# A change to a kernel

A Trainium2 kernel in raw Bass. Each change is traced through the code before it is run; then its result is given, and at the end why.

## The inputs

From the reference program:

~~~python
D_MODEL = 1024
BATCH = 1
SEQ = 512
DEPTH = 2
GRID_W = 64
CTX_LEN = 256
MLA_HEADS = 8
QK_NOPE = 64
QK_ROPE = 32
V_HEAD = 64
Q_LORA = 384
KV_LORA = 256
AXIS_ROPE = QK_ROPE // 2
ROPE_BASE = 10000.0
Q_BLOCK = 128
FNET_GROUPS = 4
FNET_GROUP_W = 64
FNET_W = FNET_GROUPS * FNET_GROUP_W
HYENA_W = 256
HYENA_CONV = 3
FILTER_EMB = 33
FILTER_ORDER = 64
DECAY_TARGET = 1e-2
FAST_DECAY_PCT = 0.3
SLOW_DECAY_PCT = 1.5
MLA_W = MLA_HEADS * V_HEAD
MIX_W = MLA_W + FNET_W + HYENA_W
OFF_Q = 0
OFF_KV = OFF_Q + Q_LORA
OFF_KR = OFF_KV + KV_LORA
OFF_F = OFF_KR + QK_ROPE
OFF_H = OFF_F + FNET_W
IN_W = OFF_H + 3 * HYENA_W
D_FF = 4 * D_MODEL
N_MOD = 6
EPS = 1e-6
N_MIXERS = 2
N_A_LAYERS = (DEPTH + 1) // 2
N_B_LAYERS = DEPTH // 2
HG_EXPAND = 128
HG_HEADS = D_MODEL // HG_EXPAND
HG_KDIM = HG_EXPAND
HG_VDIM = D_MODEL // HG_HEADS
HG_CHUNK = 32
ATT_HEAD_DIM = 128
ATT_HEADS = D_MODEL // ATT_HEAD_DIM
DILATED_GROUPS = ((128, 1), (512, 4), (2048, 16))
ROPE_THETA = 500000.0
def setup_inputs(seed=0):
    out = dict(first_inputs(seed))
    for name, value in second_inputs(seed + 1).items():
        if name != "x":
            out[name + "_2"] = value
    return out
def setup_inputs(seed=0):
    import zlib
    import numpy as np
    out = dict(_drawn_inputs(seed))
    spreads = {}
    factors = {'ctx': 3.389,
     'norm1_g': 2.864,
     'q_norm_g': 8.0,
     'kv_norm_g': 7.142,
     'hy_conv_b': 8.0,
     'hy_b1': 8.0,
     'hy_freq': 8.0,
     'hy_b2': 8.0}
    for name, (base, spread) in spreads.items():
        noise = np.random.default_rng([zlib.crc32(name.encode()), seed]).standard_normal(out[name].shape)
        drawn = base * np.exp(spread * noise) if base else spread * noise
        out[name] = jnp.asarray(drawn.astype(out[name].dtype))
    for name, factor in factors.items():
        out[name] = (out[name] * factor).astype(out[name].dtype)
    return out
~~~

## The kernel

This version passes the check below. Parts that the changes do not touch are left out, as marked.

~~~python
import itertools
import math
from contextlib import ExitStack, contextmanager
import numpy as np
import concourse.bass as bass
from concourse import mybir
F32 = mybir.dt.float32
F32R = mybir.dt.float32r
I32 = mybir.dt.int32
ALU = mybir.AluOpType
ACT = mybir.ActivationFunctionType
AX = mybir.AxisListType.X
P = 128
D = 1024
KD = D // P
LX, LC = 512, 256
T = LX + LC
X_COLS, C_COLS = (0, LX), (LX, T)
DEPTH = 2
EPS = 1e-6
HEADS, NOPE, ROPE, VDIM = 8, 64, 32, 64
# ... lines 22 to 36 left out
HALVES = ((0, LX // 2), (LX // 2, LX))
# ... lines 38 to 48 left out
    def __init__(self, nc, name, step=1):
        self.sem = nc.alloc_semaphore(name)
        self.step, self.start, self.sent = step, 0, 0
        self.turn = None
# ... lines 53 to 56 left out
    def at(self, n):
        value = (self.start + n) * self.step
        return value if self.turn is None else value + self.turn[0] * (self.turn[1] * self.step)
# ... lines 60 to 89 left out
        self.acc = signal("acc", "accumulated")
# ... lines 91 to 132 left out
        before = list(self.named)
# ... lines 134 to 142 left out
        before = {s: s.start for s in self.all()}
# ... lines 144 to 156 left out
class Split:
    def __init__(self, ctx, nc, name, shape):
        self.hi = ctx.enter_context(nc.sbuf_tensor(name + "_hi", shape, F32R))
        self.lo = ctx.enter_context(nc.sbuf_tensor(name + "_lo", shape, F32R))
        self.parts = (self.hi, self.lo)
class SplitAt:
    def __init__(self, nc, name, shape, at):
        size = 4 * shape[1] * shape[2]
        self.hi = nc.alloc_sbuf_tensor_at(name + "_hi", shape, F32R, offset=at)
        self.lo = nc.alloc_sbuf_tensor_at(name + "_lo", shape, F32R, offset=at + size)
        self.parts = (self.hi, self.lo)
class Side:
    def __init__(self, w, s, c0, n, bias):
        self.w, self.s, self.c0, self.n, self.bias = w, s, c0, n, bias
class Unit:
    def __init__(self, src, kt, n, jobs):
        self.src, self.kt, self.n, self.jobs = src, kt, n, jobs
# ... lines 174 to 180 left out
class Job:
    def __init__(self, w, a, acts, kt, m, n, engine, evac, kind="keep", hidden=None, dst=None, needs=(),
                 after=(), weights_first=True, square=None, where=None, make=None, taken=None, unit=None,
                 ready=None):
        self.where = where
        self.unit, self.ready = unit, ready or {}
        self.make, self.taken = make, taken
        self.w, self.a, self.acts, self.kt, self.m, self.n = w, a, acts, kt, m, n
# ... lines 189 to 194 stand in the diff
BEFORE = -2
def weave(main, sides):
    ahead = [[next(side, None), side] for side in sides]
    for at in itertools.chain((BEFORE,), main):
        for s in ahead:
            while s[0] is not None and s[0] <= at:
                s[0] = next(s[1], None)
    for s in ahead:
        while s[0] is not None:
            s[0] = next(s[1], None)
class Thread:
    def tensor(self, pe):
        yield from ()
    def scalar(self, act):
        yield from ()
    def vector(self, dve):
        yield from ()
# ... lines 212 to 215 left out
class Region:
    def __init__(self, S, M, slots, banks):
        self.S, self.M, self.slots, self.banks = S, M, slots, banks
        self.jobs, self.units, self.sides, self.taken = [], [], [], {}
        self.landed, self.loaded = [0] * RING, M.loaded
        M.loaded = 0
        self.held, self.slot_turn = {}, -1
        self.group_of = {}
        self.count = {"act": 0, "dve": 0}
        self.halved, self.n_wide, self.n_sums, self.last_sums = {}, 0, 0, None
        self.n_split = self.n_square = self.turn = self.norms = self.norm_batches = self.posts = self.blocks_split = 0
# ... lines 227 to 271 left out
        jobs[0].ready = needs[0]
# ... lines 273 to 278 left out
        S, M = self.S, self.M
# ... lines 280 to 287 left out
    def products(self, pe, j, k0, k1, base, share, cols=None, ready=None):
        S, M = self.S, self.M
        first = cols is None or cols[0] == 0
# ... lines 291 to 296 left out
        acc = M.ps[0:j.m, j.bank, lo:hi]
# ... lines 298 to 300 left out
        else:
            parts = [j.unit.place(t) for t in j.unit.slot]
        for k in range(k0, 0 if j.make else k1):
            for sig, n in (j.ready if ready is None else ready).get(k, ()):
                pe.wait_ge(sig.sem, sig.at(n))
# ... lines 306 to 334 left out
    def scratch(self, j):
        if j.n == LX:
            return self.M.sq[:, :, :].rearrange("p a n -> p (a n)").rearrange("p (c n) -> p c n", c=3)
        return self.M.sq[:, j.sum_nth % 2, :].rearrange("p (c n) -> p c n", c=3)
    def square_sums(self, act, j):
        S = self.S
        y, _, g, acc, fresh = j.sums
        source = self.M.ps[0:j.m, j.bank, 0:j.n] if j.engine == "act" else y
        if j.engine == "dve":
            act.wait_ge(S.by_dve.sem, S.by_dve.at(j.nth))
        if not fresh:
            both = j.n < LX and j.sum_before.n < LX
            if j.sum_nth > both:
                act.wait_ge(S["sums_added"].sem, S["sums_added"].at(j.sum_nth - both))
        dst = acc if fresh else self.scratch(j)
# ... lines 350 to 383 stand in the diff
        dve.tensor_tensor(acc[:, parts, :], acc[:, parts, :], self.scratch(j)[:, parts, :], ALU.add)\
            .then_inc(*S["sums_added"].one)
    def gpsimd(self, pool):
        S, M = self.S, self.M
        for j in self.jobs:
            if j.by_pool:
                n = j.n
                for done, added, nth, dst, i in ((S.sq_act, S.sq_add, j.square_nth, j.square[1], 0),
                                                 (S["wide_act"], S["wide_add"], j.wide_nth, j.wide[1], 1)):
# ... lines 393 to 400 stand in the diff
        landed = S.weights[u % RING]
        act.wait_ge(landed.sem, landed.at(unit.landed))
        if unit.former:
            act.wait_ge(S.acc.sem, S.acc.at(self.freed(u) + 1))
        act.activation(unit.place(unit.slot[0]), unit.place(M.ring[:, u % RING, :]), ACT.Copy).then_inc(*S.w_hi.one)
    def scalar(self, act):
        S, M = self.S, self.M
# ... lines 408 to 413 left out
        for j in self.jobs:
            m, n = j.split_nth, j.n
            if j.engine == "act" and not j.sums:
# ... lines 417 to 420 left out
                if j.kind == "relu2":
# ... lines 422 to 426 left out
                    act.activation(v2, v, ACT.Square).then_inc(*S.value.one)
                    act.wait_ge(S.value.sem, S.value.at(m + 1))
                    act.activation(j.dst(j.hidden.hi), v2, ACT.Copy).then_inc(*S.hi.one)
                else:
                    j.evac(act, acc).then_inc(*S.by_act.one)
            elif j.kind == "times":
                act.wait_ge(S.by_dve.sem, S.by_dve.at(j.nth))
                act.activation(j.dst(j.hidden.hi), M.v[:, m % 2, 0:n], ACT.Copy).then_inc(*S.hi.one)
            if j.square:
                src, dst, fresh = j.square
                act.wait_ge(S.by_dve.sem, S.by_dve.at(j.nth))
                if not fresh:
                    if j.square_nth:
                        act.wait_ge(S.sq_add.sem, S.sq_add.at(j.square_nth))
                    dst = M.sq[:, 0, 0:n]
                act.activation(dst, src, ACT.Square).then_inc(*S.sq_act.one)
            if j.wide:
                src, dst, fresh, scale = j.wide
                if not fresh:
                    if j.wide_nth:
                        act.wait_ge(S["wide_add"].sem, S["wide_add"].at(j.wide_nth))
                    dst = M.sq[:, 1, 0:n]
                act.activation(dst, src, ACT.Square, scale=scale).then_inc(*S["wide_act"].one)
# ... lines 450 to 456 left out
        S, M, unit = self.S, self.M, self.units[u]
# ... lines 458 to 460 left out
    def vector(self, dve):
        S, M = self.S, self.M
        u, halves = 1, []
# ... lines 464 to 468 left out
        for j in self.jobs:
# ... lines 470 to 474 left out
                if j.kind == "times" and m >= 2:
                    dve.wait_ge(S.lo.sem, S.lo.at(m - 1))
                j.evac(dve, M.ps[0:j.m, j.bank, 0:n]).then_inc(*S.by_dve.one)
# ... lines 478 to 484 stand in the diff
                dve.wait_ge(S.hi.sem, S.hi.at(m + 1))
                dve.tensor_tensor(j.dst(j.hidden.lo), M.v[:, m % 2, 0:n], j.dst(j.hidden.hi),
                                  ALU.subtract).then_inc(*S.lo.one)
            if j.square and not j.by_pool:
                _, dst, fresh = j.square
                dve.wait_ge(S.sq_act.sem, S.sq_act.at(j.square_nth + 1))
                if fresh:
                    dve.engine_nop().then_inc(*S.sq_add.one)
                else:
                    dve.tensor_tensor(dst, dst, M.sq[:, 0, 0:n], ALU.add).then_inc(*S.sq_add.one)
            if j.wide and not j.by_pool:
                _, dst, fresh, _ = j.wide
                dve.wait_ge(S["wide_act"].sem, S["wide_act"].at(j.wide_nth + 1))
                if fresh:
                    dve.engine_nop().then_inc(*S["wide_add"].one)
                else:
                    dve.tensor_tensor(dst, dst, M.sq[:, 1, 0:n], ALU.add).then_inc(*S["wide_add"].one)
# ... lines 502 to 505 left out
    def emit(self, nc, ahead=()):
        self.M.loaded = len(ahead)
        with self.S.stage(nc) as block:
            @block.sync
            def _(sp):
# ... lines 511 to 516 left out
            def _(pe):
                weave(self.tensor(pe), [s.tensor(pe) for s in self.sides])
            @block.scalar
            def _(act):
                weave(self.scalar(act), [s.scalar(act) for s in self.sides])
            @block.vector
            def _(dve):
                weave(self.vector(dve), [s.vector(dve) for s in self.sides])
            @block.gpsimd
            def _(pool):
                weave(self.gpsimd(pool), [s.gpsimd(pool) for s in self.sides])
class NormThread(Thread):
    SUM_BANK = 7
    def __init__(self, R, src, a, b, width, scale, bias, split, start, squares, limit, gains=0, lag=1):
        self.S, self.M, self.src, self.a, self.b, self.width = R.S, R.M, src, a, b, width
        self.scale, self.bias, self.split, self.start, self.squares = scale, bias, split, start, squares
        self.limit, self.gains, self.lag = limit, gains, lag
        self.kk = 1024 // (b - a)
        self.n_batches = KD // self.kk
        self.first, self.batch0 = R.norms, R.norm_batches
        R.norms += 1
        R.norm_batches += self.n_batches if split else 0
        R.sides.append(self)
    def needs(self):
        return {i * self.kk: [(self.S["norm_lo"], self.batch0 + i + 1)] for i in range(self.n_batches)}
    def at(self, step):
        return self.start + min(self.lag + step, self.limit)
    def batch(self, i):
        ks = slice(i * self.kk, (i + 1) * self.kk)
# ... lines 546 to 549 left out
    def tensor(self, pe):
        S, M, n = self.S, self.M, self.first
# ... lines 552 to 554 left out
        if n:
            pe.wait_ge(S["norm_ln"].sem, S["norm_ln"].at(n))
# ... lines 557 to 559 left out
        M, a, b = self.M, self.a, self.b
# ... lines 561 to 566 left out
        S = self.S
# ... lines 568 to 571 left out
    def high_parts(self, act, step, pace=0.5):
        S, a, b = self.S, self.a, self.b
        for i in range(self.n_batches):
            yield self.at(step + int(i * pace))
            ks, scr = self.batch(i)
# ... lines 577 to 585 left out
            act.activation(self.split.hi[:, ks, a:b], scr, ACT.Copy).then_inc(*S["norm_hi"].one)
    def product(self, dve, i):
        S, a, b = self.S, self.a, self.b
        ks, scr = self.batch(i)
        if self.batch0 + i >= 2:
            dve.wait_ge(S["norm_lo"].sem, S["norm_lo"].at(self.batch0 + i - 1))
        dve.tensor_tensor(scr, self.src(ks, a, b), self.spread(), ALU.mult).then_inc(*S["norm_p"].one)
    def vector(self, dve):
        S = self.S
        yield self.at(0)
        dve.wait_ge(S["norm_rstd"].sem, S["norm_rstd"].at(self.first + 1))
        yield from self.low_parts(dve, 0)
    def low_parts(self, dve, step):
        S, a, b = self.S, self.a, self.b
        self.product(dve, 0)
        self.product(dve, 1)
        for i in range(self.n_batches):
            yield self.at(step + 1 + i // 2)
            ks, scr = self.batch(i)
# ... lines 605 to 617 left out
class EntryNormThread(NormThread):
    FIRST_BANK = 6
    def __init__(self, R, sides, residual_at, *args):
        self.sides, self.wides, self.residual_at = sides, R.n_wide, residual_at
        super().__init__(R, *args)
    def turn(self):
        return self.at(0) + (0.3 if self.limit == 0 else 0)
    def tensor(self, pe):
        S, M, n, a, b = self.S, self.M, self.first, self.a, self.b
        half = a // (b - a)
        yield self.turn()
        for sig, value in ((S.sq_add, self.squares), (S["wide_add"], self.wides), (S["eps_ones"], 1)):
            pe.wait_ge(sig.sem, sig.at(value))
        pe.wait_ge(S["norm_ln"].sem, S["norm_ln"].at(n))
# ... lines 632 to 639 left out
    def scalar(self, act):
        S, M, a, b = self.S, self.M, self.a, self.b
        n, half = self.first, a // (b - a)
        rs, first = M.rs[:, a:b], M.wide[:, a:b]
# ... lines 644 to 646 left out
        act.activation(rs, M.ps[:, self.SUM_BANK, a:b], ACT.Ln, scale=1.0 / self.width, bias=M.eps_squared[:, 0:1])\
            .then_inc(*S["norm_ln"].one)
# ... lines 649 to 651 left out
        act.wait_ge(S["norm_ln"].sem, S["norm_ln"].at(n + 1))
        act.activation(rs, rs, ACT.Exp, scale=-0.5).then_inc(*S["norm_rstd"].one)
        act.wait_ge(S["entry_ln"].sem, S["entry_ln"].at(half + 1))
        act.activation(first, first, ACT.Exp, scale=-0.5).then_inc(*S["entry_rstd"].one)
        act.wait_ge(S["entry_gain"].sem, S["entry_gain"].at(1))
        yield from self.high_parts(act, 0)
    def vector(self, dve):
        S, M, a, b = self.S, self.M, self.a, self.b
        yield from super().vector(dve)
        yield self.at(8) + 1
        half = a // (b - a)
        dve.wait_ge(S["entry_rstd"].sem, S["entry_rstd"].at(half + 1))
        total, first = M.total[:, a:b], M.wide[:, a:b]
        chain(dve, S.dve, dve.scalar_tensor_tensor(total, M.ps[:, self.SUM_BANK, a:b], D * EPS * EPS, first, ALU.add,
                                                   ALU.mult))
        chain(dve, S.dve, dve.tensor_tensor(total, total, first, ALU.mult))
        dve.tensor_scalar(total, total, -D * EPS, None, ALU.add).then_inc(*S["entry_total"].one)
        for k in range(KD):
            if k % 4 == 0:
                yield self.start + self.residual_at + k // 4
            x = M.x[:, k, a:b]
# ... lines 673 to 681 stand in the diff
    def spread(self):
# ... lines 683 to 701 stand in the diff
        yield self.at(1)
        act.preload_act_table_set("natural_log_exp_and_others")
        self.rstd(act, self.SUM_BANK, S["norm_sum"], S["norm_ln"], S["norm_rstd"], self.first)
        if self.last:
            return
        act.wait_ge(S["post_mean"].sem, S["post_mean"].at(n + 1))
        act.activation(t, t, ACT.Ln, scale=1.0 / self.width, bias=M.eps[:, 0:1]).then_inc(*S["post_ln"].one)
        act.wait_ge(S["post_ln"].sem, S["post_ln"].at(n + 1))
        act.activation(t, t, ACT.Exp, scale=-0.5).then_inc(*S["post_rstd"].one)
        yield from self.high_parts(act, 2, 1)
    def mean(self, dve):
# ... lines 713 to 719 stand in the diff
        chain(dve, S.dve, dve.tensor_tensor(t, square, root, ALU.mult))
        chain(dve, S.dve, dve.scalar_tensor_tensor(t, cross, 2.0, t, ALU.mult, ALU.add))
        chain(dve, S.dve, dve.tensor_tensor(t, t, root, ALU.mult))
        chain(dve, S.dve, dve.tensor_tensor(total, total, t, ALU.add))
        dve.tensor_scalar(t, total, 0.0, None, ALU.max).then_inc(*S["post_mean"].one)
    def residual(self, dve, i):
        S, M, n, a, b = self.S, self.M, self.post, self.a, self.b
        ks, scr = self.batch(i)
        root = M.rs[:, a:b].unsqueeze(1).to_broadcast([P, self.kk, b - a])
        if self.batch0:
            dve.wait_ge(S["norm_lo"].sem, S["norm_lo"].at(self.batch0 - (i == 0)))
        chain(dve, S["post_p"], dve.tensor_tensor(scr, self.y(ks, a, b), root, ALU.mult))
        x = self.src(ks, a, b)
        dve.tensor_tensor(x, x, scr, ALU.add).then_inc(*S["post_x"].one)
    def product(self, dve, i):
        S = self.S
        dve.wait_ge(S["post_x"].sem, S["post_x"].at(2 * self.post + i + 1))
# ... lines 737 to 742 stand in the diff
            for i in range(2):
                self.residual(dve, i)
            return
# ... lines 746 to 752 left out
        for i in range(self.n_batches):
            yield self.at(3 + i)
            ks, scr = self.batch(i)
            dve.wait_ge(S["norm_hi"].sem, S["norm_hi"].at(self.batch0 + i + 1))
            dve.tensor_tensor(self.split.lo[:, ks, self.a:self.b], scr, self.split.hi[:, ks, self.a:self.b],
                              ALU.subtract).then_inc(*S["norm_lo"].one)
class LeaveThread(Thread):
    def __init__(self, R, B, dst, border, half, start):
        self.R, self.S, self.M, self.tok, self.dst, self.border, self.start = R, R.S, R.M, B.tokens, dst, border, start
        self.half = half
        self.items = [(2 * half + t, kh) for kh in range(2) for t in range(2)]
        self.banks = (0, 1, 2, 3) if half else (6,) * 4
        self.former = [R.taken[b] for b in self.banks] if half else []
        self.n0 = 4 * half
        R.sides.append(self)
    def kept(self, eng, n):
        by_dve = n // 4 + (n % 4 == 3)
        for name, count in (("left_by_dve", by_dve), ("left_by_act", n - by_dve)):
            if count:
                eng.wait_ge(self.S[name].sem, self.S[name].at(count))
    def tensor(self, pe):
        S, M = self.S, self.M
        for i, ((t, kh), bank) in enumerate(zip(self.items, self.banks)):
            yield self.start + 0.5 * i
            if i in (0, 2):
                pe.wait_ge(S["post_x"].sem, S["post_x"].at(2 * self.border.post + 1 + i // 2))
# ... lines 779 to 786 left out
        S, M = self.S, self.M
# ... lines 788 to 799 left out
    def sync(self, sp):
        S = self.S
        for i, (t, kh) in enumerate(self.items):
# ... lines 803 to 805 left out
            sp.dma_start(self.dst[t][:, c], self.tok[:, t, c]).then_inc(*S.out.one)
        if self.half:
            sp.wait_ge(S.out.sem, S.out.at(8))
class SplitThread(Thread):
    def __init__(self, R, blocks, split, lo, hi, start, made=()):
        self.made = made
        self.S, self.blocks, self.split, self.lo, self.hi, self.start = R.S, blocks, split, lo, hi, start
        self.first = R.blocks_split
        R.blocks_split += len(blocks)
        R.sides.append(self)
    def needs(self):
        return {k: [(self.S["block_lo"], self.first + n + 1)] for n, (k, _) in enumerate(self.blocks)}
    def scalar(self, act):
        yield self.start
        for sig, n in self.made:
            act.wait_ge(sig.sem, sig.at(n))
        for k, block in self.blocks:
            act.activation(self.split.hi[:, k, self.lo:self.hi], block, ACT.Copy).then_inc(*self.S["block_hi"].one)
    def vector(self, dve):
        S = self.S
        yield self.start
        for n, (k, block) in enumerate(self.blocks):
            dve.wait_ge(S["block_hi"].sem, S["block_hi"].at(self.first + n + 1))
            dve.tensor_tensor(self.split.lo[:, k, self.lo:self.hi], block, self.split.hi[:, k, self.lo:self.hi],
                              ALU.subtract).then_inc(*S["block_lo"].one)
class SideThread(Thread):
    TURN_BANKS = (6, 5)
    WIDE = 512
    def __init__(self, R, plan, sw, sa, start, pitch, gains, lag=2, free=()):
        self.S, self.M, self.plan, self.sw, self.sa = R.S, R.M, plan, sw, sa
        self.gains, self.lag, self.free = gains, lag, free
        self.times, self.done = [start], [0]
        for side, _ in plan:
            self.times.append(self.times[-1] + pitch[side.n - 1])
            self.done.append(self.done[-1] + (KD - 1) * side.n)
        self.quiet = []
        R.sides += [self, SideStore(self)]
    def at(self, u, k):
        at = self.times[u] + (self.times[u + 1] - self.times[u]) * k / KD
        for a, b in self.quiet:
            at += b - a if at > a else 0
        return at
# ... lines 848 to 851 left out
    def sync(self, sp):
        S, n = self.S, 4 * len(self.plan)
        for i in range(n):
# ... lines 855 to 857 left out
            if i == 0:
                for sig, value in self.free:
                    sp.wait_ge(sig.sem, sig.at(value))
# ... lines 861 to 867 left out
    def tensor(self, pe):
        S, M = self.S, self.M
        for u, (side, _) in enumerate(self.plan):
# ... lines 871 to 874 left out
            for c in range(side.n):
                sums = self.column(u, c)
# ... lines 877 to 882 left out
        S, M = self.S, self.M
        for u, (side, _) in enumerate(self.plan):
# ... lines 885 to 905 left out
    def __init__(self, side):
        self.side = side
    def vector(self, dve):
        S, M, sides = self.side.S, self.side.M, self.side
# ... lines 910 to 927 left out
def feature_jobs(acts, kt, blocks, groups, engine, evac, m=P, k0=0, **more):
    jobs = [
        Job(lambda w, k, c=c: w[:, k, c:c + m], lambda part, k, g=g: part[:, k0 + k, g[0]:g[1]], acts, kt, m,
            g[1] - g[0], engine(b) if callable(engine) else engine,
            evac and (lambda e, acc, b=b, g=g: evac(e, acc, b, g)),
            dst=lambda t, b=b, g=g: t[:, b, g[0]:g[1]], where=(b, g), **more)
# ... lines 934 to 936 left out
def norm(nc, S, M, src, kt, width, groups, out, scale, bias=None, split=None, k0=0, add=None, summed=None):
# ... lines 938 to 940 left out
    with S.stage(nc) as block:
        @block.scalar
        def _(act):
# ... lines 944 to 955 left out
            for k in range(kt if add is None else 0):
# ... lines 957 to 959 left out
                for a, b in groups:
                    dst = M.f[:, k % 2, a - lo:b - lo] if split else out(k, a, b)
# ... lines 962 to 968 left out
        def _(dve):
# ... lines 970 to 991 left out
        def _(pe):
# ... lines 993 to 1006 left out
def load(nc, S, pairs):
    with S.stage(nc) as block:
        @block.sync
        def _(sp):
# ... lines 1011 to 1020 left out
def px_cut(io, l, c0, jobs=()):
# ... lines 1022 to 1026 left out
    for _ in range(n):
# ... lines 1028 to 1039 left out
        jobs = []
# ... lines 1041 to 1047 left out
def braid(threads):
    ahead = [[next(t, None), t] for t in threads]
    while True:
# ... lines 1051 to 1053 left out
        first = min(live, key=lambda a: a[0])
        first[0] = next(first[1], None)
def run_braided(nc, S, threads):
    with S.stage(nc, own=True) as block:
        @block.sync
        def _(sp):
            braid([t.sync(sp) for t in threads])
        @block.tensor
        def _(pe):
            braid([t.tensor(pe) for t in threads])
        @block.scalar
        def _(act):
            braid([t.scalar(act) for t in threads])
        @block.vector
        def _(dve):
            braid([t.vector(dve) for t in threads])
        @block.gpsimd
        def _(pool):
            braid([t.gpsimd(pool) for t in threads])
class BankOwners:
    def __init__(self, M):
        self.M, self.owner, self.taken = M, {}, []
    def claim(self, pe, bank, *freed):
        for sig, n in self.owner.pop(bank, ()):
# ... lines 1078 to 1084 left out
        self.nc, self.S, self.M, self.io, self.l = nc, S, M, io, l
        self.banks = BankOwners(M)
        self.last = l == DEPTH - 1
# ... lines 1088 to 1114 left out
    def __init__(self, R, M, io, last_reader=None):
        self.S, self.M, self.io, self.last_reader = R.S, M, io, last_reader
        R.sides.append(self)
    def sync(self, sp):
        S, M = self.S, self.M
# ... lines 1120 to 1125 left out
class FourierThread(Thread):
    def __init__(self, X, sb, lo, length, banks, t_in, t_ch, t_tok, before=None):
        self.X, self.lo, self.length, self.nt, self.banks = X, lo, length, length // P, banks
        self.t_in, self.t_ch, self.t_tok, self.before = t_in, t_ch, t_tok, before
        self.half = length // 2
# ... lines 1131 to 1135 left out
        at = (np_ + 1) * wide
# ... lines 1137 to 1142 left out
        X, S = self.X, self.X.S
# ... lines 1144 to 1147 left out
    def parts(self, t):
        return (0, 1) if t < self.nt // 2 else ((0, 2) if t == self.nt // 2 else (1, 2))
    def tensor(self, pe):
        X, S, M, nt = self.X, self.X.S, self.X.M, self.nt
# ... lines 1152 to 1181 left out
        S, M, n, h = self.X.S, self.X.M, self.length, self.half
# ... lines 1183 to 1208 left out
    def __init__(self, X, t_kv, t_q):
        self.X, self.t_kv, self.t_q = X, t_kv, t_q
        groups = [X_COLS] if X.last else [X_COLS, C_COLS]
        M = X.M
        self.parts = [(3, 2, KV_LORA, [X_COLS, C_COLS], lambda i: M.f[:, i, :], (4, 5), M.rs[:, :], "kv_norm_g"),
                      (0, 3, Q_LORA, groups, lambda i: X.q_squares[:, i, :], (6, 7), M.sq[:, 0, :], "q_norm_g")]
    def scalar(self, act):
        X, S, M = self.X, self.X.S, self.X.M
        yield 0.1
        for k0, n, _, groups, squares, _, _, _ in self.parts:
# ... lines 1219 to 1223 left out
        for part, (_, _, width, groups, _, banks, rs, _) in enumerate(self.parts):
# ... lines 1225 to 1228 left out
        for part, (_, _, _, groups, _, _, rs, _) in enumerate(self.parts):
# ... lines 1230 to 1233 left out
        X, S, M = self.X, self.X.S, self.X.M
        done = 0
        for part, (_, n, _, groups, squares, banks, _, _) in enumerate(self.parts):
# ... lines 1237 to 1247 left out
        X, S, M = self.X, self.X.S, self.X.M
        for part, (k0, n, _, groups, _, _, rs, gain) in enumerate(self.parts):
# ... lines 1250 to 1258 left out
    def __init__(self, X, t_in, start):
        self.X, self.t_in, self.start = X, t_in, start
    def sync(self, sp):
        X, S = self.X, self.X.S
# ... lines 1263 to 1269 left out
        X, S, M = self.X, self.X.S, self.X.M
# ... lines 1271 to 1282 left out
        X, S, M = self.X, self.X.S, self.X.M
# ... lines 1284 to 1289 left out
    def __init__(self, X, t_in, start):
        self.X, self.t_in, self.start = X, t_in, start
    def sync(self, sp):
        X, S = self.X, self.X.S
# ... lines 1294 to 1300 left out
        X, S, M = self.X, self.X.S, self.X.M
# ... lines 1302 to 1308 left out
        X, S, M = self.X, self.X.S, self.X.M
# ... lines 1310 to 1323 left out
    def __init__(self, X, start):
        self.X, self.start = X, start
    def gpsimd(self, pool):
        X, S = self.X, self.X.S
# ... lines 1328 to 1334 left out
    def __init__(self, X, head, start, banks):
        self.X, self.head, self.start, self.banks = X, head, start, banks
        self.keys = head % 2 == 0
        kept, accs = ((5, 1) if X.last else (6, 2)), ((3, 1) if X.last else (3, 2))
        before = lambda n: head // 2 * sum(n) + head % 2 * n[0]
        self.kept, self.n_kept = before(kept), kept[head % 2]
        self.accs = before(accs)
        X.heads.append(self)
    def needs(self):
        S, h = self.X.S, self.head
# ... lines 1345 to 1351 left out
        X, M, h = self.X, self.X.M, self.head
# ... lines 1353 to 1357 left out
        X, S, M, h = self.X, self.X.S, self.X.M, self.head
# ... lines 1359 to 1381 left out
        X, S, M, h = self.X, self.X.S, self.X.M, self.head
# ... lines 1383 to 1385 left out
        scale = 1.0 / math.sqrt(QK)
# ... lines 1387 to 1404 left out
        X, S, M, h = self.X, self.X.S, self.X.M, self.head
        bank, q = self.banks[0], X.q[h % 2]
        scale = 1.0 / math.sqrt(QK)
# ... lines 1408 to 1423 left out
    def __init__(self, X, t_in):
        self.X, self.t_in = X, t_in
    def sync(self, sp):
        X, S = self.X, self.X.S
# ... lines 1428 to 1432 left out
        X, S = self.X, self.X.S
# ... lines 1434 to 1437 left out
        halves = lambda c0: w[:, :, c0:c0 + ROPE].rearrange("p m (a b) -> p m a b", a=2)
        for half in range(2):
# ... lines 1440 to 1444 left out
    def __init__(self, X, start, width):
        self.X, self.start, self.width = X, start, width
        self.units = []
        for h in range(HEADS):
            self.units += [(h, i * 2 * P, 0, T) for i in range(2)] + ([] if X.last else [(h, LX, LX, LC)])
        self.n_items, self.y_bank = 2 * len(self.units), []
        self.t_ps = X.flat[:, self.T_BANK * 512:self.T_BANK * 512 + T]
    def at(self, n, inside):
        return self.start + n * self.width / 2 + inside
# ... lines 1454 to 1456 left out
        at = n % 2 * 1024
        return self.X.flat[:, at:at + self.wide(n)]
    def scores(self, pe, n):
        X, S = self.X, self.X.S
# ... lines 1461 to 1584 left out
    def __init__(self, X, sb, lo, length, t_in, t_conv, t_z, t_f, t_b, before=None):
        self.X, self.lo, self.length, self.nt, self.before = X, lo, length, length // P, before
        self.t_in, self.t_conv, self.t_z, self.t_f, self.t_b = t_in, t_conv, t_z, t_f, t_b
        self.half = length // 2
        self.ta = sb("mx_ta", [P, self.nt // 2, 2, length], 44)
        self.ti = sb("mx_ti", [P, self.nt, 2, self.half], 52)
        self.uv = sb("mx_uv", [P, 2, length], 64)
        self.zt = sb("mx_zt", [P, self.nt, HY], 60)
        self.yf = sb("mx_yf", [P, self.nt, 2, HY], 64)
        self.kf = sb("mx_kf", [P, self.nt, 2, HY], 72)
        self.z0 = before.z0 + 2 if before else 0
        self.f0 = before.f0 + before.nt if before else 0
        self.fills = {}
# ... lines 1598 to 1723 left out
    def __init__(self, X, units, start, after=None):
        self.X, self.units, self.start, self.after = X, units, start, after
# ... lines 1726 to 1793 left out
    def at(self, name, shape, n, dtype=F32):
        return self.nc.alloc_sbuf_tensor_at(name, shape, dtype, offset=self.kb(n))
SIDES_IN, SIDES_LATE = range(4, 10), range(10, 12)
SIDE_PITCH = 5.4, 5.2
def first_layer(nc, S, M, io, l, B=None):
# ... lines 1799 to 1849 left out
    with ExitStack() as ctx:
        if last:
            h, hid, slots = B.h, B.hid1, B.slots
        else:
            h = Split(ctx, nc, f"h_mix{l}", [P, KD, hi])
            hid = SplitAt(nc, f"hid{l}", [P, KD, hi], M.slab)
            scr = ctx.enter_context(nc.sbuf_tensor(f"scr{l}", [P, 2, 1024], F32))
# ... lines 1857 to 1864 left out
        else:
            sw = ctx.enter_context(nc.sbuf_tensor("side_w0", [P, 2, 2, wide], F32))
            more = ctx.enter_context(nc.sbuf_tensor("side_a0", [P, 2, wide], F32))
# ... lines 1868 to 1957 left out
    def __init__(self, R, B, io, start, free):
        self.S, self.M, self.B, self.io, self.start, self.free = R.S, R.M, B, io, start, free
        R.sides.append(self)
# ... lines 1961 to 2002 left out
    def __init__(self, R, B, n, jobs, mix, tail):
        self.R, self.S, self.M, self.B, self.n, self.jobs, self.mix, self.tail = R, R.S, R.M, B, n, jobs, mix, tail
        self.former = [R.taken[b] for b in range(3, BANKS) if n == 0 and b in R.taken]
        self.norms = R.norms
        R.sides.append(self)
# ... lines 2008 to 2196 left out
    def __init__(self, nc, M, at):
        names = ("sg", "kk", "b", "eb", "nb", "ke", "qs", "gs")
        made = [nc.alloc_sbuf_tensor_at("r_" + n, [P, LX], F32, offset=at + 2048 * i) for i, n in enumerate(names)]
        self.sg, self.kk, self.b, self.eb, self.nb, self.ke, self.qs, self.gs = (m[:, :] for m in made)
        self.st = nc.alloc_sbuf_tensor_at("r_st", [P, LX // CHUNK, P], F32, offset=at + 2048 * len(names))
        f, sq = (t[:, :, :].rearrange("p a b -> p (a b)") for t in (M.f, M.sq))
        self.sqs, self.rn, self.vf = (f[:, i * LX:(i + 1) * LX] for i in range(3))
        self.at, self.ket, self.v = (sq[:, i * LX:(i + 1) * LX] for i in range(3))
# ... lines 2205 to 2238 left out
class DilatedThread(Thread):
    STEPS, ITEMS = 6, 4
    def __init__(self, R, B, n, ends, k_jobs, following):
        self.R, self.S, self.M, self.B, self.n, self.ends, self.k_jobs = R, R.S, R.M, B, n, ends, k_jobs
        self.following = following
        self.s_ps = R.M.ps[:, 3:5, :].rearrange("p a b -> p (a b)")[:, 0:T]
        self.t_ps = R.M.ps[:, 5:7, :].rearrange("p a b -> p (a b)")[:, 0:T]
        self.y_ps = R.M.ps[:, 7, :]
        self.former = [R.taken[b] for b in range(3, BANKS) if n == 0 and b in R.taken]
        R.sides.append(self)
    def at(self, u, inside=0):
        ends = self.following if self.following else [self.ends[-1]] * self.STEPS
        return ends[u] + (0 if self.following else inside)
# ... lines 2252 to 2262 left out
    def tensor(self, pe):
# ... lines 2264 to 2266 left out
        for u in range(self.STEPS):
            yield self.at(u, 0.18 * u)
            if u >= 2:
# ... lines 2270 to 2273 left out
                tiles = [(v[:, 0, j, :], j) for j in range(4)] + [(v[:, g, i, :], 3 + g) for g in (1, 2)]
# ... lines 2275 to 2313 left out
    def vector(self, dve):
        S, M, n, base, masks = self.S, self.M, self.n, self.n * self.ITEMS, self.B.masks
        for u in range(self.STEPS):
# ... lines 2317 to 2329 left out
            if u == self.STEPS - 1:
                dve.wait_ge(S.mixed.sem, S.mixed.at(n + 1))
                dst = M.y[:, n, :].rearrange("p (m r) -> p r m", r=4)
                dve.tensor_copy(dst, self.y_ps.rearrange("p (r m) -> p r m", r=4)).then_inc(*S.stored.one)
# ... lines 2334 to 2341 left out
    def __init__(self, attended):
        self.attended = attended
# ... lines 2344 to 2348 left out
    def __init__(self, attended, third_slot_read):
        self.attended, self.third_slot_read = attended, third_slot_read
# ... lines 2351 to 2377 left out
class TableThread(Thread):
    def __init__(self, R, dst, src, start):
        self.R, self.dst, self.src, self.start, self.batches = R, dst, src, start, R.norm_batches
        R.sides.append(self)
    def sync(self, sp):
# ... lines 2383 to 2385 left out
        sp.dma_start(self.dst, self.src).then_inc(*S.landed.one)
class DilatedBuffers:
    def __init__(self, nc, at, v_at, mask_at, rot_at):
        def sb(name, shape, offset):
            return nc.alloc_sbuf_tensor_at("d_" + name, shape, F32, offset=offset)
        size = 2 * GROUPS2 * LX * 4
        self.qk = [sb(f"qk{b}", [P, 2 * GROUPS2, LX], at + b * size) for b in range(2)]
        self.vf = sb("vf", [P, 2, LX], at + 2 * size)
        self.swp = sb("swp", [ROT, 2, LX], at + 2 * size + 4096)
        self.v = [sb(f"v{b}", [P, GROUPS2, 4, P], v_at + b * 6144) for b in range(2)]
        self.masks = sb("masks", [P, 4 * LX + 2 * P], mask_at)
        self.rot = [sb(f"rot{i}", [ROT, LX], rot_at + 2048 * i) for i in range(2)]
def dilated(R, io, h, B, normed):
# ... lines 2399 to 2452 left out
    last = []
    for n, (ends, k_jobs) in enumerate(heads):
        following = heads[n + 1][0] if n + 1 < H2 else None
        if not following:
            last.append(SplitThread(R, [(b, M.y[:, b, :]) for b in range(KD - 1)], h, 0, LX, ends[-1],
# ... lines 2458 to 2462 left out
    last.append(SplitThread(R, [(KD - 1, M.y[:, KD - 1, :])], h, 0, LX, ends[-1], [(S.stored, H2)]))
    return {**last[0].needs(), **last[1].needs()}
FFN_PARTS = ((0, 3), (3, 4), (7, 4))
N_LATE = 3
def second_network(nc, S, M, io, R, B, entered):
    gx = [X_COLS]
    h, hid, mix, slots = B.h, B.hid, B.mix, B.slots
    def summed(js, gain):
# ... lines 2471 to 2477 stand in the diff
        return e.tensor_copy(M.y[:, b, g[0]:g[1]], acc)
    def add_y(e, acc, b, g):
        y = M.y[:, b, g[0]:g[1]]
        return e.tensor_tensor(y, y, acc, ALU.add)
    def out_jobs(unit, c, g, split, kt, evac, gain):
# ... lines 2483 to 2489 stand in the diff
            at = R.add(*out_jobs(units[c], c, half, split, kt, evac, gain))
        return at
    def output(l, units, split, ready, banks):
        gain = 4 * l + 1
        group = out_jobs(units[0], 0, X_COLS, split, KD, None, gain) + out_jobs(units[1], 1, HALVES[0], split, KD,
                                                                               None, gain)
# ... lines 2496 to 2510 left out
        first = border(HALVES[0], at, gain + 1, mod)
# ... lines 2512 to 2587 left out
    dst = io["out"][0].rearrange("(t p) d -> t p d", p=P)
# ... lines 2589 to 2599 left out
class Memory:
# ... lines 2601 to 2626 left out
    def fresh(self):
# ... lines 2628 to 2634 left out
class VectorThread(Thread):
# ... lines 2636 to 2666 left out
    def sync(self, sp):
        yield -6
        sp.dma_start(self.X.M.ident[:, :], self.X.io["ident"]).then_inc(*self.X.S.landing("identity_landed").one)
# ... lines 2670 to 2688 left out
def gain_products(dve, M, s, norms=(0, 1)):
    def gain(dst, m, side, g):
# ... lines 2691 to 2701 left out
class ModulationThread(Thread):
    SLOTS = 3
    WIDE = 512
    SUM_BANK, TURN_BANK = 0, 1
    def __init__(self, X, rows, start, pitch, n):
        self.X, self.rows, self.start, self.pitch, self.n = X, rows, start, pitch, n
    def at(self, u):
        return self.start + u * self.pitch
# ... lines 2710 to 2777 left out
    def __init__(self, X, start):
        self.X, self.start = X, start
# ... lines 2780 to 2798 left out
    def __init__(self, X, lb, start):
        self.X, self.lb, self.start = X, lb, start
# ... lines 2801 to 2818 left out
class EnterThread(Thread):
    BANKS = (2, 3)
    def __init__(self, X, start, pitch):
        self.X, self.start, self.pitch = X, start, pitch
        M = X.M
        self.tok = [t[:, :, :].rearrange("p a n -> p (a n)")[:, 0:D] for t in (M.f, M.sq)]
# ... lines 2825 to 2847 left out
    def square(self, t):
# ... lines 2849 to 2871 left out
    def __init__(self, nc, ctx, S, io, length):
        nt = length // P
        self.length, self.nt, self.io, self.S = length, nt, io, S
        sb = lambda name, shape: ctx.enter_context(nc.sbuf_tensor(f"{name}{length}", shape, F32))
        self.emb, self.decay = sb("emb", [EMB, length]), sb("decay", [P, nt, 2 * HY])
        self.tk = sb("tk", [P, nt, 2, length // 2])
        self.emb_landed, self.landed = S.landing(f"filter_emb_{length}"), S.landing(f"filter_tables_{length}")
# ... lines 2879 to 3015 left out
    def __init__(self, S, M, io):
        self.S, self.M, self.io, self.banks = S, M, io, BankOwners(M)
class StoredThread(Thread):
    def __init__(self, X, at, n):
        self.X, self.at, self.n = X, at, n
# ... lines 3021 to 3148 left out
~~~

## The check

Each version is built for the chip and then run in the instruction-level simulator with its race detector on. The run must end, and the outputs must be finite and agree with the reference within bounds. A version can fail by a data race, a semaphore race, a deadlock, NaN or inf, wrong values, a read of memory that it has not written, or a refusal by the build. The simulator fills memory that was never written with NaN and refuses most reads of bytes that still belong to an earlier tile.

## Change 1, to the kernel above

~~~diff
--- before.py
+++ after.py
@@ -189,6 +189,7 @@
         self.engine, self.evac, self.kind, self.hidden, self.dst = engine, evac, kind, hidden, dst
         self.needs, self.after, self.weights_first = needs, after, weights_first
         self.square, self.wide, self.sums, self.by_pool, self.slow = square, None, None, False, False
+        self.closes = False
 def cut(w, r0, r1, c0, n=UNIT, jobs=()):
     src = w[r0:r1, bass.ds(c0, n)].rearrange("(k p) n -> p k n", p=P)
     return Unit(src, (r1 - r0) // P, n, list(jobs))
@@ -350,34 +351,23 @@
         if j.engine == "act":
             act.wait_ge(S.acc.sem, S.acc.at(j.at + 1))
             act.activation(y, source, ACT.Identity, scale=g, bias=0.0).then_inc(*S["sums_act"].one)
-            act.activation(dst[:, 2, :], source, ACT.Square, scale=g)
+            weighted = act.activation(dst[:, 2, :], source, ACT.Square, scale=g)
+            if fresh:
+                weighted.then_inc(*S["sums_added"].one)
             act.activation(dst[:, 0, :], source, ACT.Square).then_inc(*S.by_act.one)
             return
-        act.activation(dst[:, 0, :], source, ACT.Square)
+        plain = act.activation(dst[:, 0, :], source, ACT.Square)
+        if fresh:
+            plain.then_inc(*S["sums_added"].one)
         if not j.sums_last:
             act.activation(dst[:, 2, :], source, ACT.Square, scale=g)
         act.activation(y, source, ACT.Identity, scale=g, bias=0.0).then_inc(*S["sums_act"].one)
-    def add_sums(self, pool, j):
-        S = self.S
-        y, x, _, acc, fresh = j.sums
-        for sig, n in j.sums_after:
-            pool.wait_ge(sig.sem, sig.at(n))
-        pool.wait_ge(S["sums_act"].sem, S["sums_act"].at(j.sum_nth + 1))
-        if fresh:
-            pool.tensor_tensor(acc[:, 1, :], y, x, ALU.mult).then_inc(*S["sums_added"].one)
-            return
-        if not j.sums_last:
-            pool.tensor_tensor(self.scratch(j)[:, 1, :], y, x, ALU.mult).then_inc(*S["sums_product"].one)
     def added_by_dve(self, j):
         return j.sums and not j.sums[4]
     def add_half(self, dve, j):
         S, acc = self.S, j.sums[3]
-        parts = slice(0, 1 if j.sums_last else 3)
-        if j.sums_last:
-            dve.wait_ge(S["sums_act"].sem, S["sums_act"].at(j.sum_nth + 1))
-        else:
-            products = sum(1 for o in self.jobs[:j.at + 1] if o.sums and not o.sums[4] and not o.sums_last)
-            dve.wait_ge(S["sums_product"].sem, S["sums_product"].at(products))
+        parts = slice(0, 1) if j.sums_last else slice(0, 3, 2)
+        dve.wait_ge(S["sums_act"].sem, S["sums_act"].at(j.sum_nth + 1))
         if j.engine == "act":
             self.wait_done(dve, j)
         dve.wait_ge(S["sums_added"].sem, S["sums_added"].at(j.sum_nth))
@@ -393,8 +383,6 @@
                     pool.wait_ge(done.sem, done.at(nth + 1))
                     pool.wait_ge(added.sem, added.at(nth))
                     pool.tensor_tensor(dst, dst, M.sq[:, i, 0:n], ALU.add).then_inc(*added.one)
-            if j.sums:
-                self.add_sums(pool, j)
         yield 0
     def high(self, act, u):
         S, M, unit = self.S, self.M, self.units[u]
@@ -478,7 +466,7 @@
             for other in halves:
                 self.add_half(dve, other)
             halves = [j] if self.added_by_dve(j) else []
-            if halves and not (j.at + 1 < len(self.jobs) and self.jobs[j.at + 1].sums):
+            if halves and (j.closes or not (j.at + 1 < len(self.jobs) and self.jobs[j.at + 1].sums)):
                 self.add_half(dve, j)
                 halves = []
             if j.kind != "keep":
@@ -673,9 +661,9 @@
             o = dve.scalar_tensor_tensor(x, x, M.col("final_norm_g", k=k), M.wide[:, a:b], ALU.mult, ALU.mult)
         o.then_inc(*S["entered"].one)
 class BorderThread(NormThread):
-    SECOND_BANK = 6
-    def __init__(self, R, y, last, *args):
-        self.y, self.last, self.sums = y, last, R.n_sums
+    CROSS_BANK = 6
+    def __init__(self, R, tiles, y, last, *args):
+        self.tiles, self.y, self.last, self.sums = tiles, y, last, R.n_sums
         self.post = R.posts
         R.posts += 1
         super().__init__(R, *args)
@@ -683,19 +671,45 @@
         return self.M.rs[:, LX:T].unsqueeze(1).to_broadcast([P, self.kk, self.b - self.a])
     def tensor(self, pe):
         S, M, n, a, b = self.S, self.M, self.post, self.a, self.b
+        if not self.last:
+            yield from self.cross_products(pe)
         yield self.start + 1.3
         pe.wait_ge(S["sums_added"].sem, S["sums_added"].at(self.sums))
         pe.wait_ge(S["norm_ln"].sem, S["norm_ln"].at(self.first))
+        if n:
+            pe.wait_ge(S["post_mean"].sem, S["post_mean"].at(n))
         pe.matmul(M.ps[:, self.SUM_BANK, 0:b - a], M.ones[:, :], M.sums[:, 0, a:b], start=True, stop=True)\
             .then_inc(*S["norm_sum"].one)
         if self.last:
             return
-        if n:
-            pe.wait_ge(S["post_mean"].sem, S["post_mean"].at(n))
-        for i in (1, 2):
-            mm = pe.matmul(M.ps[:, self.SECOND_BANK, (i - 1) * (b - a):i * (b - a)], M.ones[:, :], M.sums[:, i, a:b],
-                           start=True, stop=True)
-        mm.then_inc(*S["post_sum"].one)
+        pe.matmul(M.ps[:, self.SUM_BANK, b - a:2 * (b - a)], M.ones[:, :], M.sums[:, 2, a:b], start=True, stop=True)
+        yield self.start + 1.75
+        pe.wait_ge(S["norm_ln"].sem, S["norm_ln"].at(self.first + 1))
+        pe.wait_ge(S["cross_kept"].sem, S["cross_kept"].at(n + 1))
+        pe.matmul(M.ps[:, self.SUM_BANK, 0:b - a], M.ones[:, :], M.sums[:, 1, a:b], start=True, stop=True)\
+            .then_inc(*S["post_sum"].one)
+    def cross_products(self, pe):
+        S, M, n, a, b = self.S, self.M, self.post, self.a, self.b
+        for i, j in enumerate(self.tiles):
+            yield j.at + 0.8
+            if i == 0:
+                for sig, count in j.sums_after:
+                    pe.wait_ge(sig.sem, sig.at(count))
+                if n:
+                    pe.wait_ge(S["cross_kept"].sem, S["cross_kept"].at(n - n % 2))
+            pe.wait_ge(S["sums_act"].sem, S["sums_act"].at(j.sum_nth + 1))
+            k = j.where[0]
+            for c in range(a, b, P):
+                mm = pe.matmul(M.ps[:, self.CROSS_BANK, c:c + P], M.x[:, k, c:c + P], M.y[:, k, c:c + P],
+                               start=i == 0 and c == 0, stop=i == len(self.tiles) - 1, skip_group_check=True)
+        mm.then_inc(*S["cross_sum"].one)
+    def keep_cross(self, dve):
+        S, M, n, a, b = self.S, self.M, self.post, self.a, self.b
+        dve.wait_ge(S["cross_sum"].sem, S["cross_sum"].at(n + 1))
+        diagonal = M.ident[:, :].unsqueeze(1).to_broadcast([P, (b - a) // P, P])
+        dve.tensor_tensor(M.sums[:, 1, a:b].rearrange("p (i c) -> p i c", c=P),
+                          M.ps[:, self.CROSS_BANK, a:b].rearrange("p (i c) -> p i c", c=P), diagonal, ALU.mult)\
+            .then_inc(*S["cross_kept"].one)
     def scalar(self, act):
         S, M, n = self.S, self.M, self.post
         t = M.rs[:, LX:T]
@@ -713,7 +727,7 @@
         S, M, n, a, b = self.S, self.M, self.post, self.a, self.b
         w = b - a
         t, total, root = M.rs[:, LX:T], M.total[:, a:b], M.rs[:, a:b]
-        cross, square = (M.ps[:, self.SECOND_BANK, i * w:(i + 1) * w] for i in range(2))
+        cross, square = (M.ps[:, self.SUM_BANK, i * w:(i + 1) * w] for i in range(2))
         dve.wait_ge(S["post_sum"].sem, S["post_sum"].at(n + 1))
         if n:
             dve.wait_ge(S["norm_p"].sem, S["norm_p"].at(self.batch0))
@@ -737,6 +751,9 @@
         super().product(dve, i)
     def vector(self, dve):
         S, n = self.S, self.post
+        if not self.last:
+            yield self.at(0)
+            self.keep_cross(dve)
         yield self.at(1)
         dve.wait_ge(S["norm_rstd"].sem, S["norm_rstd"].at(self.first + 1))
         if self.last:
@@ -2471,7 +2488,7 @@
         for j in js:
             b, (a, e) = j.where
             j.sums = (M.y[:, b, a:e], M.x[:, b, a:e], M.gain2[:, gain, b:b + 1], M.sums[:, :, a:e], b == 0)
-            j.sums_last, j.slow = gain == 7, a > 0
+            j.sums_last, j.slow, j.gain_row = gain == 7, a > 0, gain
             j.sums_after = [(S["entered"], 2)] if gain == 1 else [(S["post_x"], gain - 1)]
         return js
     def keep_y(e, acc, b, g):
@@ -2483,7 +2500,9 @@
         engine = "act" if evac is None else "dve"
         return on(unit, summed(feature_jobs(split, kt, [(2 * c, 0), (2 * c + 1, P)], [g], engine, evac), gain))
     def border(half, at, scale=None, bias=None, limit=2 * N_LATE):
-        return BorderThread(R, lambda ks, a, b: M.y[:, ks, a:b], scale is None, lambda ks, a, b: M.x[:, ks, a:b], *half, D,
+        R.jobs[at].closes = True
+        tiles = [j for j in R.jobs if j.sums and j.gain_row == R.jobs[at].gain_row and j.where[1][0] <= half[0] < j.where[1][1]]
+        return BorderThread(R, tiles, lambda ks, a, b: M.y[:, ks, a:b], scale is None, lambda ks, a, b: M.x[:, ks, a:b], *half, D,
                             scale and (lambda k, a: M.gain2[:, scale, k:k + 1]), bias, scale and h, at, 0, limit, 0, 0)
     def late(units, split, kt, evac, half, gain):
         for c in range(4 - N_LATE, 4):
~~~

### Trace

**1. The diff, hunk by hunk.**
- `Job`: new flag `closes`.
- `square_sums`: in the fresh case ScalarE now increments `sums_added`.
- `add_sums` and its pool call go, with the semaphore `sums_product`. Row 1 of `M.sums` loses its old writer.
- `add_half`: `parts` becomes rows 0 and 2, and the wait becomes `sums_act`.
- `vector`: `halves` is also flushed at `j.closes`.
- `BorderThread`: `SECOND_BANK` becomes `CROSS_BANK` (6), with a new `tiles` argument. The tensor side is rewritten, with new `cross_products` and `keep_cross` and semaphores `cross_sum` and `cross_kept`. `mean` reads bank 7.
- `summed` and `border`: add `gain_row`, the tile list and `closes`.

**2. `sums_added` on fresh jobs.** The removed pool block waited on `sums_after` and `sums_act`, then incremented once. ScalarE now increments once per fresh job, on `weighted` (act) or `plain` (dve). The total per group is unchanged: one fresh increment plus one from each `add_half`. For `sum_nth` 1, `add_half` waits `sums_act` at 2 and `sums_added` at 1. On an act job `sums_act` precedes the two squares, but `wait_done` follows for `by_act`, which sits on the last square. On a dve job the Identity is last. Counts agree.

**3. Rows of `M.sums`.** Rows 0 and 2 come from ScalarE and `add_half`. Row 1 is written by `keep_cross` and read by the late ones-matmul after `cross_kept` at `n + 1`. When `gain == 7`, only row 0 is added and only row 0 is read, since the last border returns early. No row is read unwritten.

**4. The cross product's arithmetic.** Each matmul forms `x[:, k, c:c+P].T @ y[:, k, c:c+P]`, 128 by 128, summed over k. Its diagonal is the per-token dot product. The mask by `M.ident` followed by a ones-matmul puts that sum on every partition. `keep_cross` has one PSUM input and one SBUF input, which VectorE allows. The output is 256 fp32 columns, half a bank.

**5. Does the second half ever get a start flag?** `start=i == 0 and c == 0` is true only for the half with a = 0. For a = 256, c takes 256 and 384, so no flag is set. The Trainium skill's page on PSUM says the flag clears the written bits over the whole 2 KiB bank in the written quadrants. The first half's opening matmul therefore clears columns 256 to 511 too, and the second half's first write there overwrites. Both threads start from the same full-width job with b = 0, and the first-half thread is created first, so weave issues it first. The wait `n - n % 2` holds the next pair until both halves are kept.

**6. Can the tile wait at `j.at + 0.8` block PE inside job j itself?** The entry thread waits for job `start`'s squares at `start + 0.3` when `limit == 0`, so a job is complete at its index and 0.8 falls within the next one. The waited `sums_act` is issued by then. `keep_cross` is yielded at `at`; the exact main yields of `vector` are left out. The old PE wait at `start + 1.3` was later still, and with the waited `sums_act` issued by then the PE side likely has no new cycle here.

**7. Bank sharing.** The row 0 matmul into bank 7 carries `norm_sum`, and the row 2 matmul follows at columns `b - a` to `2 * (b - a)` of the same bank. ScalarE's Ln may start once `norm_sum` arrives, and no wait separates it from the row 2 write. Formerly rows 1 and 2 went to bank 6. The columns are disjoint, but the Trainium skill's page on PSUM states that a collision goes by bank and quadrant, not address. Whether this is reported depends on overlap or on the detector's granularity. It stands as a possible B.

**8. The moved `post_mean` wait.** Before, `if self.last: return` came ahead of `if n: pe.wait_ge(S["post_mean"].sem, S["post_mean"].at(n))`. Now the wait stands before the norm sum and applies to last borders as well. Who increments `post_mean`? Only `mean`, at its final `tensor_scalar`. For a last border `vector` runs `for i in range(2): self.residual(dve, i)` and returns, and `scalar` returns too, so no `mean` runs.

**9. Counting it.** `R.posts += 1` runs for every border, last ones included. `residual` covers two batches, and with `kk = 1024 // (b - a)` two batches fill KD = 8 only at width 256. So the end of the network needs two last borders, which matches `LeaveThread`'s two halves. With gain rows 1, 3, 5 and 7, posts run 0 to 7, and 6 and 7 are last.
- Post 0: no wait. Post 1 waits for 1, which post 0 supplies.
- Post 5 waits for 5, supplied by posts 0 to 4.
- Post 6 waits for 6, supplied by posts 0 to 5.
- Post 7 waits for 7, but post 6 is last and adds nothing. The total stays 6.

If the true number of borders differed, the second last border would still wait for one more than the non-last borders can give.

**10. Consequence.** PE stops at that wait, so `norm_sum` for post 7 is never sent. ScalarE's `rstd`, then VectorE's wait on `norm_rstd`, then `post_x` and the second `LeaveThread` never proceed. The old order returned after the norm matmul and never met this wait.

**11. Weighing.** The deadlock on post 7's `post_mean` does not depend on timing. The unordered bank 7 access of step 7 comes earlier in the run, but it touches disjoint columns and counts only by bank. The forecast is a hang on the second last border, with a bank conflict as the alternative.

Verdict before the run: it deadlocks (chance of passing: 4 in 100).

### Result

The version failed with a data race.

~~~text
PsumBankConflict: PSUM bank conflict (core 0): Activation READ(ps) and the earlier PE WRITE(ps) both use PSUM bank 7, partitions 0-31, and nothing orders them: the earlier instruction is PE instruction #9672 and engine Activation is only synchronized with PE instructions through #9671.
Prior Instruction I-17195 :  PE Matmult out=[dt.float32@ps_set+3840:[[4096, 128], [1, 256]]] in=[dt.float32@sums_10995_set+1024:[[1536, 128], [1, 256]], dt.float32@ones_set:[[128, 128], [1, 128]]] start_tensor_calc=True stop_tensor_calc=True tile_size=(128, 128) tile_position=(0, 0) 
Current Instruction I-25572 : ACT Activation wait:S[vectors]>=14 out=[dt.float32@rs_set:[[768, 128], [1, 256]]] in=[dt.float32@ps_set+3584:[[4096, 128], [1, 256]], dt.float32@eps_set:[[1, 128], [1, 1]], 0.0009765625, 0] func=ActivationFunctionType.Ln  update:S[vectors_turned]++1
~~~

## Trying a fix

Step 7 found it: the bank 7 write at 3840 is the `M.sums[:, 2, a:b]` product, the Ln read at 3584 waits only for `norm_sum` on the product before it. Steps 8 to 10 found post 7's unreachable `post_mean` count.

~~~diff
--- before.py
+++ after.py
@@ -667,4 +667,5 @@
         self.post = R.posts
         R.posts += 1
+        self.closed = [o.at for o in R.jobs if o.closes][-2:][0]
         super().__init__(R, *args)
     def spread(self):
@@ -678,10 +679,11 @@
         pe.wait_ge(S["norm_ln"].sem, S["norm_ln"].at(self.first))
         if n:
-            pe.wait_ge(S["post_mean"].sem, S["post_mean"].at(n))
-        pe.matmul(M.ps[:, self.SUM_BANK, 0:b - a], M.ones[:, :], M.sums[:, 0, a:b], start=True, stop=True)\
+            pe.wait_ge(S["post_mean"].sem, S["post_mean"].at(n - (self.last and a > 0)))
+        mm = pe.matmul(M.ps[:, self.SUM_BANK, 0:b - a], M.ones[:, :], M.sums[:, 0, a:b], start=True, stop=True)
+        if self.last:
+            mm.then_inc(*S["norm_sum"].one)
+            return
+        pe.matmul(M.ps[:, self.SUM_BANK, b - a:2 * (b - a)], M.ones[:, :], M.sums[:, 2, a:b], start=True, stop=True)\
             .then_inc(*S["norm_sum"].one)
-        if self.last:
-            return
-        pe.matmul(M.ps[:, self.SUM_BANK, b - a:2 * (b - a)], M.ones[:, :], M.sums[:, 2, a:b], start=True, stop=True)
         yield self.start + 1.75
         pe.wait_ge(S["norm_ln"].sem, S["norm_ln"].at(self.first + 1))
@@ -698,4 +700,6 @@
                 if n:
                     pe.wait_ge(S["cross_kept"].sem, S["cross_kept"].at(n - n % 2))
+            if n and j.at > self.closed:
+                pe.wait_ge(S["cross_kept"].sem, S["cross_kept"].at(n))
             pe.wait_ge(S["sums_act"].sem, S["sums_act"].at(j.sum_nth + 1))
             k = j.where[0]
~~~

`norm_sum` now comes from the last bank 7 write before Ln, one increment per border as before. Second-half tiles behind the preceding border's job wait until `keep_cross` has read bank 6; earlier full-width tiles do not, so no cycle is expected. The last pair both wait for six means. Risks are the left-out yields of `vector`, the job order in left-out lines, and other users of bank 6 during the longer cross sum. Chance of passing: 66 in 100.

The patched version passed the check.

The pass confirms that moving the `norm_sum` increment to the row 2 matmul orders it before the Ln. It cures the fault by order, adding no wait; the norm sum's signal now also covers row 2. The `cross_kept` wait and the `post_mean` count were not run alone, so neither hunk is proven. The pass met no deadlock at the `self.closed` wait; that this wait reaches every second-half product that could meet the first half's read of bank 6 rests on left-out job order. The patched version was not run on a chip.

## Why change 1 failed

The deciding rule is in the Trainium skill's page on PSUM: TensorE writes and ScalarE reads must be kept apart by bank × quadrant, not by address.

In the earlier kernel rows 1 and 2 went to `SECOND_BANK = 6`, so the Ln had bank 7 to itself. An increment covers its own matmul and those before it, not one issued behind it. On a chip the same overlap raises `PSUM_COLLISION` and colliding reads mostly return wrong data (not run).

The trace in hindsight. Step 7 found the pair and its cause, then closed it as "a possible B" that depends on "overlap or on the detector's granularity". Step 11 then discounted it because it "touches disjoint columns and counts only by bank". The rule quoted in step 7 already says that address does not matter, and the pair is unordered in every non-last border, the first of which precedes the last borders. Ranking it behind the hang was the error.

The hang of steps 8 to 10 rests on printed code, except for the count of eight borders, some of whose calls are left out. No run showed it. The patched version excludes it under that count: its wait is for 6 in posts 6 and 7.

The patched version also adds a wait on `cross_kept` for second-half products behind the preceding border's job.

To carry over. When a change moves a matmul into a PSUM bank and quadrant that another engine reads, check that the matmul is ordered against that read, before or after it, even at disjoint columns. An increment on the preceding matmul orders nothing issued behind it.
